# A change to a kernel

A Trainium2 kernel in raw Bass. Each change is traced through the code before it is run; then its result is given, and at the end why.

## The inputs

From the reference program:

~~~python
D_MODEL = 1024
BATCH = 1
SEQ = 256
DEPTH = 1
N_META = 16
CHUNK = 128
META_PAD = (-N_META) % CHUNK
RET_HEADS = 8
RET_DK = 64
RET_DV = 128
RET_QK_W = RET_HEADS * RET_DK
RET_V_W = RET_HEADS * RET_DV
MLA_HEADS = 8
MLA_Q_RANK = 384
MLA_KV_RANK = 256
MLA_NOPE = 64
MLA_ROPE = 32
MLA_DV = 64
MLA_QK = MLA_NOPE + MLA_ROPE
D_FF = ((-(-8 * D_MODEL // 3) + 255) // 256) * 256
ROPE_BASE = 10000.0
RMS_EPS = 1e-6
GN_EPS = 1e-5
SPLIT_SIZES = (RET_QK_W, RET_QK_W, RET_V_W, RET_V_W, MLA_Q_RANK, MLA_KV_RANK, MLA_ROPE, D_MODEL, D_MODEL)
SPLIT_IDX = tuple(int(s) for s in np.cumsum(SPLIT_SIZES)[:-1])
D_IN = int(sum(SPLIT_SIZES))
DEPTH_2 = 2
N_EVEN = (DEPTH_2 + 1) // 2
N_ODD = DEPTH_2 // 2
MIX_W = D_MODEL
A_WIDTH = MIX_W // 2
A_GROUPS = 8
A_GDIM = A_WIDTH // A_GROUPS
B_WIDTH = MIX_W // 2
B_HEADS = 8
B_HDIM = B_WIDTH // B_HEADS
QBLOCK = 128
C_HEADS = 4
C_V = MIX_W // C_HEADS
C_QK = C_V // 2
C_CHUNK = 128
CONV_W = 4
D_FF_2 = 4 * D_MODEL
EPS = 1e-6
def setup_inputs(seed=0):
    out = dict(first_inputs(seed))
    for name, value in second_inputs(seed + 1).items():
        if name != "x":
            out[name + "_2"] = value
    return out
def setup_inputs(seed=0):
    import zlib
    import numpy as np
    out = dict(_drawn_inputs(seed))
    spreads = {}
    factors = {'norm_mix_w': 2.985,
     'ret_gn_w': 6.405,
     'mla_q_norm_w': 8.0,
     'mla_kv_norm_w': 8.0,
     'norm_ffn_w': 3.245,
     'sg_ln_g_2': 3.972,
     'sg_ln_b_2': 8.0,
     'sb_q_norm_g_2': 5.48,
     'sb_k_norm_g_2': 5.459,
     'od_conv_b_2': 8.0,
     'od_i_b_2': 64.0,
     'od_out_norm_g_2': 3.643}
    for name, (base, spread) in spreads.items():
        noise = np.random.default_rng([zlib.crc32(name.encode()), seed]).standard_normal(out[name].shape)
        drawn = base * np.exp(spread * noise) if base else spread * noise
        out[name] = jnp.asarray(drawn.astype(out[name].dtype))
    for name, factor in factors.items():
        out[name] = (out[name] * factor).astype(out[name].dtype)
    return out
~~~

## The kernel

This version passes the check below. Parts that the changes do not touch are left out, as marked.

~~~python
from contextlib import ExitStack
import concourse.bass as bass
from concourse import mybir
F32 = mybir.dt.float32
F32R = mybir.dt.float32r
ALU = mybir.AluOpType
ACT = mybir.ActivationFunctionType
AX_X = mybir.AxisListType.X
P = 128
D = 1024
KT = D // P
S = 256
META = 16
L = S + META
HEADS = 8
D_FF, D_MLP = 2816, 4096
W_CHUNK = 2048
RING = 4
AHEAD = 2
EPS, GN_EPS = 1e-6, 1e-5
KEY_BLOCKS = [(0, 128), (128, 128), (256, 16)]
CONST_COLS = {}
_at = 0
for _name, _w in (("ident", 128), ("ones", 128), ("ones_half", 128), ("neg_tri", 128), ("neg_ones", 128),
                  ("rot_ret", 128), ("rot_mla", 96), ("cos_ret", L), ("sin_ret", L), ("cos_mla", L),
                  ("sin_mla", L), ("rel", 3 * S)):
    CONST_COLS[_name] = (_at, _w)
    _at += _w
N_CONST = _at
LATE_COLS = {}
_at = 0
# ... lines 32 to 34 left out
N_LATE = _at
PAR_COLS = {}
# ... lines 37 to 42 left out
N_PAR = _at
REGION = {"f1": 3200, "f2": 2176, "f3": 2112, "f4": 2112, "f5": 2048, "f6": 2304}
class Lane:
    def __init__(self, engine, sems, step):
        self.engine, self.sems, self.step = engine, sems, step
        self.base, self.here, self.i, self.per = {}, {}, None, {}
    def value(self, name):
        v = self.base.get(name, 0) + self.here.get(name, 0)
        return v if self.i is None or not self.per.get(name) else self.i * self.per[name] + v
    def post(self, ins, name):
        ins.then_inc(self.sems[name], 1)
        self.here[name] = self.here.get(name, 0) + 1
        self.engine.wait_ge(self.sems[name], self.value(name))
    def run(self, ins):
        self.post(ins, self.step)
    def enter(self, i, per):
        self.flush()
        self.i, self.per = i, per
    def leave(self, turns):
        assert self.here == {k: v for k, v in self.per.items() if v}, (self.here, self.per)
        for k, v in self.per.items():
            self.base[k] = self.base.get(k, 0) + v * turns
        self.here, self.i, self.per = {}, None, {}
    def flush(self):
        for k, v in self.here.items():
            self.base[k] = self.base.get(k, 0) + v
        self.here = {}
class Sems(dict):
    def __init__(self, make):
        super().__init__()
        self.make = make
    def __missing__(self, name):
        self[name] = self.make(name)
        return self[name]
def at(f, n, i):
    return f(n) if i is None else i * (f(n + RING) - f(n)) + f(n)
def plan_chunks(w):
    chunks, index = [], {}
    def add(name, *parts):
        index[name] = len(chunks)
        chunks.append(parts)
    def cols(ap, c0, width, kt=KT):
        v = ap.rearrange("(k p) n -> p k n", p=P)
        return (lambda m: v[:, :, c0:c0 + width]), kt, width
    def stripe(name, ap, c0, n, width=256, kt=KT):
        for j in range(n):
            add(f"{name}{j}", cols(ap, c0 + j * width, width, kt))
    w_in = w["w_in"][0]
    stripe("rq", w_in, 0, 2)
    stripe("rk", w_in, 512, 2)
    stripe("rv", w_in, 1024, 4)
    add("c0", cols(w_in, 3072, 256))
    add("c1", cols(w_in, 3328, 256))
    add("c2", cols(w_in, 3584, 160))
    stripe("rg", w_in, 2048, 4)
    stripe("gm", w_in, 4768, 4)
    stripe("uq", w["w_uq"][0], 0, 2, 384, 3)
    add("ukv", cols(w["w_uk"][0], 0, 512, 2), cols(w["w_uv"][0], 0, 512, 2))
    stripe("ro", w["w_ret_out"][0], 0, 4)
    stripe("gr", w_in, 3744, 4)
    stripe("mo", w["w_mla_out"][0], 0, 2, 512, 4)
    stripe("wo", w["w_o"][0], 0, 4)
    def hidden_stream(tag, n, up, down):
        for k in range(n):
            add(f"{tag}A{k}", *up(k))
            if k >= 1:
                add(f"{tag}B{k - 1}", *down(k - 1))
        add(f"{tag}B{n - 1}", *down(n - 1))
    def up_cols(ap, width):
        v = ap.rearrange("(k p) n -> p k n", p=P)
        return lambda k: ((lambda c: v[:, :, bass.ds(c * width, width)]), KT, width, k)
    def down_rows(ap, kt):
        v = ap.rearrange("(b k p) n -> b p k n", p=P, k=kt)
        return lambda k: ((lambda c: v[bass.ds(c, 1)].rearrange("b p k n -> (b p) k n")), kt, D, k)
    gate, upp = up_cols(w["w_ffn_gate"][0], 128), up_cols(w["w_ffn_up"][0], 128)
    half = w["w_ffn_down"][0]
    ffn_down = down_rows(half, 1)
    hidden_stream("ffn", D_FF // P, lambda k: (gate(k), upp(k)), lambda k: (ffn_down(k),))
    ev = w["ev_w_in_2"][0]
    stripe("sq", ev, 1024, 2)
    stripe("sk", ev, 1536, 2)
    stripe("sv", ev, 2048, 2)
    stripe("za", ev, 0, 4)
    stripe("eo", w["ev_w_out_2"][0], 0, 4)
    m1, m2 = up_cols(w["mlp_w1_2"][0], 256), down_rows(w["mlp_w2_2"][0], 2)
    hidden_stream("m0", D_MLP // 256, lambda k: (m1(k),), lambda k: (m2(k),))
    od = w["od_w_in_2"][0]
    add("gates", cols(od, 3072, 8))
    stripe("qk", od, 0, 4)
    stripe("ov", od, 1024, 4)
    stripe("og", od, 2048, 4)
    stripe("oo", w["od_w_out_2"][0], 0, 4)
    n1, n2 = up_cols(w["mlp_w1_2"][1], 256), down_rows(w["mlp_w2_2"][1], 2)
    hidden_stream("m1", D_MLP // 256, lambda k: (n1(k),), lambda k: (n2(k),))
    return chunks, index
def build(nc, w, params, consts, late, ln_gb, out):
    chunks, index = plan_chunks(w)
    landed, total = [], [0] * RING
    for n, parts in enumerate(chunks):
        total[n % RING] += 16 * len(parts)
        landed.append(total[n % RING])
    def width_of(n):
        return sum(p[1] * p[2] for p in chunks[n])
    with ExitStack() as ctx:
        def sb(name, shape, dt=F32):
            return ctx.enter_context(nc.sbuf_tensor(name, shape, dt))
        sems = Sems(lambda name: ctx.enter_context(nc.semaphore(name)))
        raw = sb("raw", [P, RING, W_CHUNK])
        whi = sb("whi", [P, RING, W_CHUNK], F32R)
        wlo = sb("wlo", [P, RING, W_CHUNK], F32R)
        x_all = sb("x_all", [P, KT, L])
        x2 = x_all[:, :, META:L]
# ... lines 155 to 162 left out
        proj = ctx.enter_context(nc.psum_tensor("proj", [P, 4, 512], F32))
        aux = ctx.enter_context(nc.psum_tensor("aux", [P, 4, 512], F32))
        def C(name):
            a, n = CONST_COLS[name]
            return cst[:, a:a + n]
        def V(name, j=0):
            a, _ = PAR_COLS[name]
            return par[:, a + j:a + j + 1]
        late_at = CONST_COLS["rot_ret"][0]
        def LC(name):
            a, n = LATE_COLS[name]
            return cst[:, late_at + a:late_at + a + n]
        def f(name, a, *dims):
            n = 1
            for d in dims:
                n *= d
            ap = reg[name][:, a:a + n]
            if len(dims) == 1:
                return ap
            if len(dims) == 2:
                return ap.rearrange("p (a b) -> p a b", a=dims[0])
            return ap.rearrange("p (a b c) -> p a b c", a=dims[0], b=dims[1])
        def W(part, n, off, kt, cols):
            t = (whi, wlo)[part]
            return t[:, n % RING, off:off + kt * cols].rearrange("p (k n) -> p k n", k=kt)
        def bc(ap, n):
            return ap[:, None, :].to_broadcast([ap.shape[0], n, ap.shape[1]])
# ... lines 190 to 199 left out
        preq, prek = f("f4", 0, 4, S), f("f4", 4 * S, 4, L)
        q_ret, k_ret = f("f3", 0, 4, S), f("f3", 4 * S, 4, L)
        rv_feat = f("f2", 0, 8, L)
        rv_tok = f("f1", 0, 3, D)
# ... lines 204 to 211 left out
        th_m = f("f5", 0, 8, S)
        q_all, q_pre = f("f1", 0, 8, S), f("f3", 0, 8, S)
        k_all = f("f2", 0, 8, L)
        v_feat = f("f6", 0, 4, L)
        v_tok = f("f4", 0, 3, 512)
        prob = f("f1", 2048, 2, 2, L)
        pt = f("f6", 0, 3, S)
        yr = f("f3", 0, 8, S)
        def o_mla(a):
            return f("f6", 768 + a * S, S) if a < 3 else f("f6", 1536, S)
        block = ctx.enter_context(nc.Block())
        FFN = dict(tag="ffn", n=D_FF // P, kt=1, k0=0)
        M0 = dict(tag="m0", n=D_MLP // 256, kt=2, k0=D_FF // P)
        M1 = dict(tag="m1", n=D_MLP // 256, kt=2, k0=D_FF // P + D_MLP // 256)
        loop_first = {d["tag"]: index[d["tag"] + "A0"] for d in (FFN, M0, M1)}
        in_loop = set()
        for d in (FFN, M0, M1):
            in_loop |= set(range(loop_first[d["tag"]], loop_first[d["tag"]] + 2 * d["n"]))
        order = {n: j for j, n in enumerate(m for m in range(len(chunks)) if m not in in_loop)}
        def ckv_split(a, k):
            flat = v[:, a, 3:8, :].rearrange("p k t -> p (k t)")
            return flat[:, k * L:(k + 1) * L]
        @block.sync
        def _(sp):
            def load(n, i=None):
                if n >= RING:
                    sp.wait_ge(sems["lo_ready"], at(lambda m: m - RING + 1, n, i))
                off = 0
                for part in chunks[n]:
                    src, kt, width = part[:3]
                    c = None if len(part) < 4 else (part[3] if i is None else i * 2 + part[3])
                    dst = raw[:, n % RING, off:off + kt * width].rearrange("p (k n) -> p k n", k=kt)
                    sp.dma_start(dst, src(c)).then_inc(sems[f"raw_landed{n % RING}"], 16)
                    off += kt * width
            x, meta = w["x"][0], w["meta_tokens"]
            sp.dma_start(cst[:, 0:P], consts[:, 0:P]).then_inc(sems["ident_in"], 16)
            sp.dma_start(x_tok[0:META, 0, :], meta).then_inc(sems["x_in"], 16)
            sp.dma_start(x_tok[META:P, 0, :], x[0:P - META, :]).then_inc(sems["x_in"], 16)
            sp.dma_start(x_tok[:, 1, :], x[P - META:2 * P - META, :]).then_inc(sems["x_in"], 16)
            sp.dma_start(x_tok[0:META, 2, :], x[S - META:S, :]).then_inc(sems["x_in"], 16)
            sp.dma_start(par[:, :], params).then_inc(sems["par_in"], 16)
            load(0)
            sp.dma_start(cst[:, P:N_CONST], consts[:, P:N_CONST]).then_inc(sems["const_in"], 16)
            def stream(d):
                g = loop_first[d["tag"]]
                for n in range(g, g + 3):
                    load(n)
                turns = (d["n"] - 2) // 2
                with sp.Fori(0, turns) as i:
                    for j in range(4):
                        load(g + 3 + j, i)
                load(g + 2 * d["n"] - 1)
            n = 1
            for d, tag in ((FFN, "ffn"), (M0, "m0"), (M1, "m1")):
                while n < loop_first[tag]:
                    load(n)
                    n += 1
                if tag == "ffn":
                    sp.wait_ge(sems["q_mla_roped"], 1)
                    sp.dma_start(cst[:, late_at:late_at + N_LATE], late).then_inc(sems["late_in"], 16)
                stream(d)
                n += 2 * d["n"]
                if tag == "ffn":
                    sp.wait_ge(sems["merged"], 1)
                    sp.dma_start(f("f6", 0, 8, P), w["sg_w_2"][0].rearrange("g t s -> t g s")).then_inc(sems["sg_in"], 16)
                    sp.dma_start(f("f6", 1024, 2, 512), ln_gb).then_inc(sems["sg_in"], 16)
            for j in range(4):
                c, b = j // 2 * 512, j % 2
                sp.wait_ge(sems["out_ready"], j + 1)
                sp.dma_start(out[0, b * P:(b + 1) * P, c:c + 512], f("f4", 512 * j, 512)).then_inc(sems["stored"], 16)
            sp.wait_ge(sems["stored"], 64)
        @block.tensor
        def _(pe):
            mm = nc.tensor.matmul
            def split_mm(o, w_of, x_of, kt, first=True, last=True, skip=False, gate=None):
                ins = None
                for k in range(kt):
                    if gate:
                        gate(k)
                    for j, (a, b) in enumerate(((0, 0), (0, 1), (1, 0))):
                        ins = mm(o, w_of(a, k), x_of(b, k), start=first and k == 0 and j == 0,
                                 stop=last and k == kt - 1 and j == 2, skip_group_check=skip)
                return ins
            def read_out(name):
                pe.wait_ge(sems["proj_free"], order[index[name]] + 1)
            def begin(n):
                pe.wait_ge(sems["lo_ready"], n + 1)
                m = order[n]
                if m >= 2:
                    pe.wait_ge(sems["proj_free"], m - 1)
                return m, 2 * (m % 2)
            def finish(ins):
                ins.then_inc(sems["chunk_used"], 1)
            def by_pair(norm_no):
                def gate(k):
                    if k % 2 == 0:
                        pe.wait_ge(sems["u_ready"], 4 * norm_no + k // 2 + 1)
                return gate
            def project(name, blocks=2, src=u, t0=0, t=L, kt=KT, width=256, m=P, step=P, off=0, gate=None):
                n = index[name]
                _, b = begin(n)
                for j in range(blocks):
                    ins = split_mm(proj[0:m, b + j, 0:t],
                                   lambda a, k: W(a, n, off, kt, width)[:, k, j * step:j * step + m],
                                   lambda a, k: src[:, a, k, t0:t0 + t], kt, gate=gate if j == 0 else None)
                finish(ins)
            def project_tokens(name, width=256, gate=None):
                n = index[name]
                _, b = begin(n)
                for j in range(2):
                    ins = split_mm(proj[:, b + j, 0:width],
                                   lambda a, k: u[:, a, k, META + j * P:META + (j + 1) * P],
                                   lambda a, k: W(a, n, 0, KT, width)[:, k, :], KT, gate=gate if j == 0 else None)
                finish(ins)
            def sum_squares(tokens, norm_no, per_token=False, second=False):
                pe.wait_ge(sems["sq_ready"], 4 * norm_no + 4)
                for e, squares in enumerate((sq_of(tokens), f("f3", 0, KT, S)) if second else (sq_of(tokens),)):
                    for k in range(KT):
                        ins = mm(aux[:, e, 0:tokens], C("ones"), squares[:, k, :], start=k == 0, stop=k == KT - 1)
                    if per_token:
                        for b in range(2):
                            for k in range(KT):
                                ins = mm(aux[:, 2, 2 * e + b:2 * e + b + 1], squares[:, k, b * P:(b + 1) * P], C("ones")[:, 0:1],
                                         start=k == 0, stop=k == KT - 1)
                ins.then_inc(sems["sumsq"], 1)
            def sq_of(tokens):
                return sq if tokens == L else f("f2", 0, KT, S)
            pe.wait_ge(sems["ident_in"], 16)
            pe.wait_ge(sems["x_in"], 64)
            for k in range(KT):
                bank = (proj if k < 4 else aux)[:, k % 4, :]
                for b, (t, m) in enumerate(KEY_BLOCKS):
                    ins = nc.tensor.transpose(bank[:, t:t + m], x_tok[0:m, b, k * P:(k + 1) * P], C("ident")[0:m, 0:m])
                ins.then_inc(sems["x_turned"], 1)
            pe.wait_ge(sems["x_ready"], 2)
            project("rq0", t0=META, t=S, gate=by_pair(0))
            pe.wait_ge(sems["const_in"], 16)
            pe.wait_ge(sems["x_ready"], KT)
            sum_squares(L, 0)
            project("rq1", t0=META, t=S)
            project("rk0")
            read_out("rq1")
            pe.wait_ge(sems["rms_ready"], 1)
            for j in range(2):
                ins = mm(aux[:, j, :], C("rot_ret"), preq[:, 2 * j:2 * j + 2, :], start=True, stop=True)
            ins.then_inc(sems["q_rotated"], 1)
            project("rk1")
            project("rv0")
            read_out("rk1")
            pe.wait_ge(sems["q_roped"], 1)
            for j in range(4):
# ... lines 363 to 367 left out
            project("c0", t0=META, t=S)
            for b, (t, m) in enumerate(KEY_BLOCKS):
                for hh in range(2):
                    j = 2 * b + hh
# ... lines 372 to 386 left out
            def ret_scores(h):
                b, p0 = 2 * (h % 2), 64 * (h % 2)
                if h >= 2:
                    pe.wait_ge(sems["o_ready"], h - 1)
                for j, (t, m) in enumerate(KEY_BLOCKS):
                    o = aux[:, b, j * S:(j + 1) * S] if j < 2 else aux[0:m, b + 1, 0:S]
                    ins = mm(o, k_ret[p0:p0 + 64, h // 2, t:t + m], q_ret[p0:p0 + 64, h // 2, :], start=True, stop=True)
                ins.then_inc(sems["ret_scores"], 1)
            def ret_values(h):
                pe.wait_ge(sems["sd_ready"], h + 1)
                for j, (t, m) in enumerate(KEY_BLOCKS):
                    ins = mm(aux[:, 2 * (h % 2) + 1, S:2 * S], rv_tok[0:m, j, h * P:(h + 1) * P], sd[0:m, h % 2, j, :],
                             start=j == 0, stop=j == 2)
                ins.then_inc(sems["ret_out"], 1)
# ... lines 401 to 419 left out
            def query_chunk(j):
                n = index[f"uq{j}"]
                _, b = begin(n)
                for q in range(4):
                    ins = split_mm(proj[0:96, b + q // 2, (q % 2) * S:(q % 2 + 1) * S],
                                   lambda a, k: W(a, n, 0, 3, 384)[:, k, 96 * q:96 * q + 96],
                                   lambda a, k: v[:, a, k, :], 3)
                finish(ins)
# ... lines 428 to 461 left out
            def mla_scores(h):
                if h:
                    pe.wait_ge(sems["mla_exp"], h)
                for b in range(2):
                    ins = mm(aux[:, b, 0:L], q_all[0:96, h, b * P:(b + 1) * P], k_all[0:96, h, :], start=True, stop=True)
                ins.then_inc(sems["mla_scores"], 1)
            def mla_turn(h):
                pe.wait_ge(sems["prob_ready"], h + 1)
                if h:
                    pe.wait_ge(sems["o_mla_ready"], h)
                for j, (t, m) in enumerate(KEY_BLOCKS):
                    for b in range(2):
                        o = aux[:, 2, j * S + b * P:j * S + (b + 1) * P] if j < 2 else aux[0:m, 3, b * P:(b + 1) * P]
                        ins = nc.tensor.transpose(o, prob[:, h % 2, b, t:t + m], C("ident"))
                ins.then_inc(sems["prob_turned"], 1)
            def mla_values(h):
                pe.wait_ge(sems["pt_ready"], h + 1)
                p0 = 64 * (h % 2)
                for j, (t, m) in enumerate(KEY_BLOCKS):
                    ins = mm(aux[p0:p0 + 64, 3, S:2 * S], v_tok[0:m, j, 64 * h:64 * h + 64], pt[0:m, j, :],
                             start=j == 0, stop=j == 2)
                ins.then_inc(sems["mla_out"], 1)
            mla_scores(0)
            for h in range(HEADS):
# ... lines 486 to 488 left out
                if h < 4:
                    if h == 0:
                        pe.wait_ge(sems["y_ret_ready"], 1)
                    project(f"ro{h}", src=v, t=S)
                else:
                    project(f"gr{h - 4}", t0=META, t=S)
# ... lines 495 to 505 left out
            for c in range(4):
                project(f"wo{c}", src=v, t=S)
            def hidden_layer(d, norm_no):
                tag, n_h, kt, k0 = d["tag"], d["n"], d["kt"], d["k0"]
                g = loop_first[tag]
                def up(n, k, i=None, gate=None):
                    pe.wait_ge(sems["lo_ready"], at(lambda m: m + 1, n, i))
                    if k0 + k >= 2:
                        pe.wait_ge(sems["hidden_val"], k0 + k - 1 if i is None else i * 2 + (k0 + k - 1))
                    for j in range(2):
                        first_gate = gate if j == 0 else None
                        if tag == "ffn":
                            ins = split_mm(proj[:, 2 * (k % 2) + j, 0:S], lambda a, q: W(a, n, 1024 * j, KT, P)[:, q, :],
                                           lambda a, q: u[:, a, q, META:L], KT, gate=first_gate)
                        else:
                            ins = split_mm(proj[:, 2 * (k % 2) + j, 0:S], lambda a, q: W(a, n, 0, KT, 256)[:, q, j * P:(j + 1) * P],
                                           lambda a, q: u[:, a, q, META:L], KT, gate=first_gate)
                    finish(ins)
                def down(n, k, i=None, first=False, last=False):
                    pe.wait_ge(sems["lo_ready"], at(lambda m: m + 1, n, i))
                    pe.wait_ge(sems["hidden_ready"], k0 + k + 1 if i is None else i * 2 + (k0 + k + 1))
                    for q in range(kt):
                        for j in range(8):
                            ins = None
                            for s, (a, b) in enumerate(((0, 0), (0, 1), (1, 0))):
                                ins = mm(aux[:, j // 2, (j % 2) * S:(j % 2 + 1) * S],
                                         W(a, n, 0, kt, D)[:, q, j * P:(j + 1) * P], v[:, b, 2 * (k % 2) + q, :],
                                         start=first and q == 0 and s == 0 and j % 2 == 0,
                                         stop=last and q == kt - 1 and s == 2, skip_group_check=True)
                            if last and q == kt - 1 and j in (1, 3, 5):
                                ins.then_inc(sems["down_bank"], 1)
                    finish(ins)
                pe.wait_ge(sems["proj_free"], order[g - 1] if order[g - 1] % 2 else order[g - 1] + 1)
                up(g, 0, gate=by_pair(norm_no))
                sum_squares(S, norm_no)
                pe.wait_ge(sems["proj_free"], order[g - 1] + 1)
                up(g + 1, 1)
                pe.wait_ge(sems["rms_ready"], norm_no + 1)
                down(g + 2, 0, first=True)
                with pe.Fori(0, (n_h - 2) // 2) as i:
                    up(g + 3, 2, i)
                    down(g + 4, 1, i)
                    up(g + 5, 3, i)
                    down(g + 6, 2, i)
                down(g + 2 * n_h - 1, n_h - 1, last=True)
            hidden_layer(FFN, 1)
            pe.wait_ge(sems["hidden_val"], M0["k0"])
            project("sq0", t0=META, t=S, gate=by_pair(2))
            sum_squares(S, 2, per_token=True, second=True)
            for name in ("sq1", "sk0", "sk1"):
                project(name, t0=META, t=S)
            pe.wait_ge(sems["rms_ready"], 3)
            for j in range(2):
                pe.wait_ge(sems["sb_sq_ready"], j + 1)
                for q in range(2):
                    ins = mm(aux[:, 2 * j + q, :], C("ones_half"), f("f1", 0, 4, S)[:, 2 * q:2 * q + 2, :] if j == 0
                             else f("f1", 1024, 4, S)[:, 2 * q:2 * q + 2, :], start=True, stop=True)
                ins.then_inc(sems["sb_sumsq"], 1)
            project_tokens("sv0")
            project_tokens("sv1")
            pe.wait_ge(sems["sg_in"], 32)
# ... lines 567 to 570 left out
            pe.wait_ge(sems["sg_t_ready"], 1)
            sb_q, sb_k, sb_v = f("f3", 0, 4, S), f("f3", 1024, 4, S), f("f5", 0, 2, 512)
            def sb_scores(a):
                if a:
                    pe.wait_ge(sems["sb_out_ready"], a)
                for e in range(2):
                    p0 = 64 * e
                    mm(aux[:, e, 0:S], sb_k[p0:p0 + 64, a, 0:P], sb_q[p0:p0 + 64, a, :], start=True, stop=True)
                    ins = mm(aux[:, e, S:S + P], sb_k[p0:p0 + 64, a, P:S], sb_q[p0:p0 + 64, a, P:S], start=True, stop=True)
                ins.then_inc(sems["sb_scores"], 1)
            def sb_suffix(a):
                pe.wait_ge(sems["sb_soft"], a + 1)
                soft = f("f2", 768, 2, 384)
                for e in range(2):
                    mm(aux[:, 2 + e, 0:S], C("neg_tri"), soft[:, e, 0:S], start=True, stop=False, skip_group_check=True)
                    mm(aux[:, 2 + e, P:S], C("neg_ones"), soft[:, e, S:S + P], start=False, stop=True, skip_group_check=True)
                    ins = mm(aux[:, 2 + e, S:S + P], C("neg_tri"), soft[:, e, S:S + P], start=True, stop=True)
                ins.then_inc(sems["sb_suffix"], 1)
            def sb_values(a):
                pe.wait_ge(sems["sb_attn"], a + 1)
                attn = f("f2", 768, 2, 384)
                for e in range(2):
                    h = 2 * a + e
                    o = aux[64 * e:64 * e + 64, 0, :]
                    mm(o[:, 0:S], sb_v[:, 0, 64 * h:64 * h + 64], attn[:, e, 0:S], start=True, stop=False, skip_group_check=True)
                    ins = mm(o[:, P:S], sb_v[:, 1, 64 * h:64 * h + 64], attn[:, e, S:S + P], start=False, stop=True,
                             skip_group_check=True)
                ins.then_inc(sems["sb_out"], 1)
            read_out("sv1")
# ... lines 600 to 613 left out
            ya = f("f1", 2048, 2, 512)
            for q in range(4):
                for b in range(2):
                    ins = nc.tensor.transpose(aux[:, 2 + q // 2, (q % 2) * S + b * P:(q % 2) * S + (b + 1) * P],
                                              ya[:, b, q * P:(q + 1) * P], C("ident"))
            ins.then_inc(sems["ya_turned"], 1)
            pe.wait_ge(sems["y_even_ready"], 1)
            for c in range(4):
                project(f"eo{c}", src=v, t=S)
            hidden_layer(M0, 3)
            pe.wait_ge(sems["hidden_val"], M1["k0"])
            project_tokens("gates", 8, gate=by_pair(4))
            sum_squares(S, 4, per_token=True)
            project("qk0", t0=META, t=S)
            pe.wait_ge(sems["gates_ready"], 1)
            for j in range(2):
                for b in range(2):
                    ins = nc.tensor.transpose(aux[0:4, 1 + j, b * P:(b + 1) * P], gat[:, 8 * b + 4 * j:8 * b + 4 * j + 4], C("ident"))
            ins.then_inc(sems["gates_turned"], 1)
            project("qk1", t0=META, t=S)
            rows = f("f6", 1536, 3, S)
            pe.wait_ge(sems["rows_ready"], 1)
            for b in range(2):
                ins = nc.tensor.transpose(aux[:, 0, 4 * b:4 * b + 4], rows[0:4, 0, b * P:(b + 1) * P], C("ident")[0:4, 0:4])
            ins.then_inc(sems["a_turned"], 1)
            project("qk2", t0=META, t=S)
# ... lines 640 to 644 left out
            pe.wait_ge(sems["a_cols_ready"], 1)
            oqk = f("f3", 0, 8, S)
            ov = f("f5", 0, 2, D)
            osd = f("f6", 384, 384)
            oh = f("f1", 0, 8, S)
            for h in range(4):
# ... lines 651 to 654 left out
                pick = LC("pick_head")[0:4, h * P:(h + 1) * P]
                mm(aux[:, 1, 0:S], pick, rows[0:4, 1, :], start=True, stop=True)
                mm(aux[:, 1, S:2 * S], pick, rows[0:4, 2, :], start=True, stop=True).then_inc(sems["o_scores"], 1)
                project(f"og{h}", t0=META, t=S)
                pe.wait_ge(sems["osd_ready"], h + 1)
                mm(aux[:, 2, 0:S], C("ones"), osd[:, 0:S], start=True, stop=False, skip_group_check=True)
                mm(aux[:, 2, P:S], C("ones"), osd[:, S:S + P], start=False, stop=True,
                   skip_group_check=True).then_inc(sems["o_den"], 1)
                for j in range(2):
                    c = 256 * h + 128 * j
                    mm(aux[:, 3, j * S:(j + 1) * S], ov[:, 0, c:c + P], osd[:, 0:S], start=True, stop=False, skip_group_check=True)
                    ins = mm(aux[:, 3, j * S + P:(j + 1) * S], ov[:, 1, c:c + P], osd[:, S:S + P], start=False, stop=True,
                             skip_group_check=True)
                ins.then_inc(sems["o_num"], 1)
            pe.wait_ge(sems["oh_sq_ready"], 1)
            osq = f("f2", 0, 8, S)
            for h in range(4):
                for j in range(2):
                    ins = mm(aux[:, h, 0:S], C("ones"), osq[:, 2 * h + j, :], start=j == 0, stop=j == 1)
            ins.then_inc(sems["oh_sumsq"], 1)
            pe.wait_ge(sems["y_odd_ready"], 1)
# ... lines 676 to 688 left out
        def _(eng):
            act = nc.scalar.activation
            A = Lane(eng, sems, "act_step")
            done = [0]
            def split(n, i=None):
                eng.wait_ge(sems[f"raw_landed{n % RING}"], at(lambda m: landed[m], n, i))
                if n >= RING:
                    eng.wait_ge(sems["chunk_used"], at(lambda m: m - RING + 1, n, i))
                wd = width_of(n)
                A.post(act(whi[:, n % RING, 0:wd], raw[:, n % RING, 0:wd], ACT.Copy), "hi_ready")
            def pump(n):
                while done[0] <= min(n + AHEAD, len(chunks) - 1):
                    split(done[0])
                    done[0] += 1
            def root(src, dst, scale, eps_ap, name):
                A.post(act(dst, src, ACT.Sqrt, bias=eps_ap, scale=scale), name)
            def read_out(name):
                eng.wait_ge(sems["proj_free"], order[index[name]] + 1)
# ... lines 707 to 716 left out
            A.post(act(small[:, 4:20], par[:, PAR_COLS["decay_f"][0]:PAR_COLS["decay_f"][0] + 16], ACT.Exp), "lg_ready")
            eng.wait_ge(sems["sumsq"], 1)
            root(aux[:, 0, 0:L], r_all[:, 0, :], 1.0 / D, eps, "root_ready")
            for name in ("rq0", "rq1", "rk0", "rk1", "rv0", "rv1", "rv2", "rv3", "c0", "c1", "c2"):
# ... lines 721 to 754 left out
            def soft(h):
                eng.wait_ge(sems["neg_max"], h + 1)
                for b in range(2):
                    ins = act(prob[:, h % 2, b, :], aux[:, b, 0:L], ACT.Exp, bias=nb[:, b:b + 1], scale=96.0 ** -0.5,
                              accum_out=sums[:, b:b + 1])
                    if b == 0:
                        A.run(ins)
                A.post(ins, "mla_exp")
# ... lines 763 to 778 left out
            A.post(act(v[:, 0, :, :], yr, ACT.Copy, scale=0.5), "merged_hi")
            def norm(source, gain, norm_no, per_token=False, second=False):
                for c in range(4):
                    if isinstance(source, str):
# ... lines 783 to 796 left out
                    A.post(ins, "sq_ready")
                eng.wait_ge(sems["sumsq"], norm_no + 1)
                if per_token:
                    A.run(act(r_tok, aux[:, 2, 0:2], ACT.Sqrt, bias=eps, scale=1.0 / D))
                root(aux[:, 0, 0:S], r_all[:, 0, 0:S], 1.0 / D, eps, "root_ready")
            def hidden_layer(d):
                tag, n_h, k0 = d["tag"], d["n"], d["k0"]
                g = loop_first[tag]
                def step(n, k, i=None):
                    if i is None:
                        pump(n)
                    else:
                        split(n + AHEAD, i)
                    if k is None:
                        return
                    kk = (lambda c: k0 + k + c if i is None else i * 2 + (k0 + k + c))
                    def buffer_free():
                        if k >= 1:
                            eng.wait_ge(sems["chunk_used"], at(lambda m: m, g + 2 * k - 1, i))
                    if tag == "ffn":
                        eng.wait_ge(sems["ffn_gate_scaled"], kk(1))
                        A.post(act(proj[:, 2 * (k % 2), 0:S], f("f1", 0, S), ACT.Tanh, scale=0.5), "ffn_gate_tanh")
                        eng.wait_ge(sems["hidden_val"], kk(1))
                        buffer_free()
                        A.post(act(v[:, 0, 2 * (k % 2), :], f("f1", 256, S), ACT.Copy), "hidden_hi")
                    else:
                        eng.wait_ge(sems["hidden_val"], kk(1))
                        buffer_free()
                        A.post(act(v[:, 0, 2 * (k % 2):2 * (k % 2) + 2, :], f("f1", 512, 2, S), ACT.Copy), "hidden_hi")
                step(g, 0)
                turns = (n_h - 2) // 2
                with eng.Fori(0, turns) as i:
                    A.enter(i, {"hi_ready": 4, "hidden_hi": 2, "ffn_gate_tanh": 2 if tag == "ffn" else 0})
                    step(g + 1, 1, i)
                    step(g + 2, None, i)
                    step(g + 3, 2, i)
                    step(g + 4, None, i)
                A.leave(turns)
                done[0] += 4 * turns
                step(g + 2 * n_h - 3, n_h - 1)
                pump(g + 2 * n_h - 2)
                pump(g + 2 * n_h - 1)
# ... lines 839 to 916 left out
        def _(eng):
            ve = nc.vector
            B = Lane(eng, sems, "dve_step")
            done = [0]
            free = [0]
            def tt(o, a, b, op):
                return ve.tensor_tensor(o, a, b, op)
            def stt(o, a, s, b, op0, op1):
                return ve.scalar_tensor_tensor(out=o, in0=a, scalar=s, in1=b, op0=op0, op1=op1)
            def ts(o, a, s, op, s2=None, op2=None):
                return ve.tensor_scalar(o, a, s, s2, op) if op2 is None else ve.tensor_scalar(o, a, s, s2, op, op2)
            def split(n, i=None):
                eng.wait_ge(sems["hi_ready"], at(lambda m: m + 1, n, i))
                wd = width_of(n)
                s = n % RING
                B.post(tt(wlo[:, s, 0:wd], raw[:, s, 0:wd], whi[:, s, 0:wd].bitcast(F32), ALU.subtract), "lo_ready")
            def pump(n):
                while done[0] <= min(n + AHEAD, len(chunks) - 1):
                    split(done[0])
                    done[0] += 1
            def arrive(name):
                n = index[name]
                pump(n)
                eng.wait_ge(sems["chunk_used"], n + 1)
                return 2 * (order[n] % 2)
            def freed(ins):
                B.post(ins, "proj_free")
            def hi32(ap):
                return ap.bitcast(F32)
# ... lines 946 to 952 left out
            eng.wait_ge(sems["par_in"], 16)
            def lo_pair(c, gain, norm_no, x=x2, t0=META):
                for k in (2 * c, 2 * c + 1):
                    eng.wait_ge(sems["u_hi"], 8 * norm_no + k + 1)
                    ins = stt(u[:, 1, k, t0:L], x[:, k, :], gain(k), hi32(u[:, 0, k, t0:L]), ALU.mult, ALU.subtract)
                    if k % 2 == 0:
                        B.run(ins)
                B.post(ins, "u_ready")
# ... lines 961 to 1023 left out
            def decay_arg(h):
                B.run(ts(dec[:, 0:2, :], rel[:, 0:2, :], lgf[:, h:h + 1], ALU.mult))
                B.run(ts(dec[0:META, 2, :], rel[0:META, 2, :], lgf[0:META, h:h + 1], ALU.mult))
                B.run(stt(dec[:, 0:2, :], rel[:, 0:2, :], lgb[:, h:h + 1], dec[:, 0:2, :], ALU.mult, ALU.min))
                B.post(stt(dec[0:META, 2, :], rel[0:META, 2, :], lgb[0:META, h:h + 1], dec[0:META, 2, :], ALU.mult, ALU.min), "dec_arg")
# ... lines 1029 to 1050 left out
            def query_part(j):
                pb = arrive(f"uq{j}")
                src = proj[0:96, pb:pb + 2, :].rearrange("p a (b t) -> p (a b) t", b=2)
                freed(tt(q_pre[0:96, 4 * j:4 * j + 4, :], src, bc(r_all[0:96, 1, 0:S], 4), ALU.mult))
# ... lines 1055 to 1094 left out
            def soft_max(h):
                eng.wait_ge(sems["mla_scores"], h + 1)
                B.run(ve.reduce_max(mx, aux[:, 0:2, 0:L], AX_X))
                B.post(ts(nb, mx, -(96.0 ** -0.5), ALU.mult), "neg_max")
                eng.wait_ge(sems["mla_exp"], h + 1)
                B.run(ve.reciprocal(rs, sums))
                for b in range(2):
                    ins = ts(prob[:, h % 2, b, :], prob[:, h % 2, b, :], rs[:, b:b + 1], ALU.mult)
                    if b == 0:
                        B.run(ins)
                B.post(ins, "prob_ready")
# ... lines 1106 to 1130 left out
            for c in range(2):
                b = arrive(f"mo{c}")
                t = th_m[:, 4 * c:4 * c + 4, :]
                freed(stt(t, t, 1.0, proj[:, b:b + 2, :].rearrange("p a (b t) -> p (a b) t", b=2), ALU.add, ALU.mult))
            B.post(tt(yr, yr, th_m, ALU.add), "merged")
            eng.wait_ge(sems["merged_hi"], 1)
            B.post(stt(v[:, 1, :, :], yr, 0.5, hi32(v[:, 0, :, :]), ALU.mult, ALU.subtract), "merged_ready")
            def add_blocks(name, gain, norm_no):
                for c in range(4):
                    b = arrive(f"{name}{c}")
                    t = x2[:, 2 * c:2 * c + 2, :]
                    freed(tt(t, t, proj[:, b:b + 2, 0:S], ALU.add))
                    if c:
                        lo_pair(c - 1, gain, norm_no)
                lo_pair(3, gain, norm_no)
            rms = r_all[:, 0, 0:S]
            def norm_scale(norm_no, per_token=False):
                eng.wait_ge(sems["root_ready"], norm_no + 3)
                if per_token:
                    B.run(ve.reciprocal(r_tok, r_tok))
                B.post(ve.reciprocal(rms, rms), "rms_ready")
            def hidden_layer(d, no, gain=None, norm_no=None):
                tag, n_h, k0 = d["tag"], d["n"], d["k0"]
                g = loop_first[tag]
                def step(n, k, i=None):
                    if i is None:
                        pump(n)
                    else:
                        split(n + AHEAD, i)
                    if k is None:
                        return
                    kk = (lambda c: k0 + k + c if i is None else i * 2 + (k0 + k + c))
                    eng.wait_ge(sems["chunk_used"], at(lambda m: m + 1, n, i))
                    b, slot = 2 * (k % 2), 2 * (k % 2)
                    if tag == "ffn":
                        g0, hid = f("f1", 0, S), f("f1", 256, S)
                        B.post(tt(g0, proj[:, b, 0:S], rms, ALU.mult), "ffn_gate_scaled")
                        eng.wait_ge(sems["ffn_gate_tanh"], kk(1))
                        B.run(stt(g0, proj[:, b, 0:S], 1.0, g0, ALU.add, ALU.mult))
                        B.post(tt(hid, g0, proj[:, b + 1, 0:S], ALU.mult), "hidden_val")
                        eng.wait_ge(sems["hidden_hi"], kk(1))
                        B.post(tt(v[:, 1, slot, :], hid, hi32(v[:, 0, slot, :]), ALU.subtract), "hidden_ready")
                    else:
                        rl, hid = f("f1", 0, 2, S), f("f1", 512, 2, S)
                        B.run(ts(rl, proj[:, b:b + 2, 0:S], 0.0, ALU.max))
                        B.post(tt(hid, rl, rl, ALU.mult), "hidden_val")
                        eng.wait_ge(sems["hidden_hi"], kk(1))
                        B.post(tt(v[:, 1, slot:slot + 2, :], hid, hi32(v[:, 0, slot:slot + 2, :]), ALU.subtract), "hidden_ready")
                step(g, 0)
                turns = (n_h - 2) // 2
                with eng.Fori(0, turns) as i:
                    B.enter(i, {"lo_ready": 4, "hidden_val": 2, "hidden_ready": 2, "dve_step": 2,
                                "ffn_gate_scaled": 2 if tag == "ffn" else 0})
                    step(g + 1, 1, i)
                    step(g + 2, None, i)
                    step(g + 3, 2, i)
                    step(g + 4, None, i)
                B.leave(turns)
                done[0] += 4 * turns
                step(g + 2 * n_h - 3, n_h - 1)
                pump(g + 2 * n_h - 2)
                pump(g + 2 * n_h - 1)
                if tag != "ffn":
                    B.run(tt(rms, rms, rms, ALU.mult))
                for c in range(4):
                    if c < 3:
                        eng.wait_ge(sems["down_bank"], 3 * no + c + 1)
                    else:
                        eng.wait_ge(sems["chunk_used"], g + 2 * n_h)
                    t = f("f1", 512 * (c % 2), 2, S)
                    B.run(stt(t, auxh[:, 2 * c:2 * c + 2, :], 0.5 if tag == "ffn" else 1.0, bc(rms, 2), ALU.mult, ALU.mult))
                    pair = x2[:, 2 * c:2 * c + 2, :]
                    B.post(tt(pair, pair, t, ALU.add), "final_ready" if tag == "m1" else "x_new")
                    if gain and c:
                        lo_pair(c - 1, gain, norm_no)
                if gain:
                    lo_pair(3, gain, norm_no)
# ... lines 1208 to 1240 left out
            B.post(ins, "sb_qk_ready")
            def per_token(name, dst, width=256):
                b = arrive(name)
                for j in range(2):
                    ins = ts(dst(j), proj[:, b + j, 0:width], r_tok[:, j:j + 1], ALU.mult)
                    if j == 0:
                        B.run(ins)
                freed(ins)
# ... lines 1249 to 1325 left out
            def conv(c):
                for k in range(KT // 4 * c, KT // 4 * (c + 1)):
                    o = conv_out[:, k, :]
                    B.run(ts(o, conv_in[:, k, 0:S], V("conv_w", k), ALU.mult, V("conv_b", k), ALU.add))
                    for q in range(1, 4):
                        ins = stt(o, conv_in[:, k, q:q + S], V("conv_w", 8 * q + k), o, ALU.mult, ALU.add)
                        if q < 3 or k < KT - 1:
                            B.run(ins)
                return ins
# ... lines 1335 to 1381 left out
def host_constants():
    import numpy as np
    def rope(half, rows):
        inv = np.float32(10000.0) ** (-np.arange(half, dtype=np.float32) / np.float32(half))
        ang = np.arange(L, dtype=np.float32)[None, :] * inv[rows % half][:, None]
        return np.cos(ang), np.sin(ang)
    def rotation(size, starts, half):
        m = np.zeros((P, size), np.float32)
        for s in starts:
            for j in range(half):
                m[s + half + j, s + j] = -1.0
                m[s + j, s + half + j] = 1.0
        return m
# ... lines 1395 to 1402 left out
    parts = {"ident": np.eye(P), "ones": one, "ones_half": half_block, "neg_tri": -np.tril(one), "neg_ones": -one,
             "rot_ret": rotation(P, (0, 64), 32), "rot_mla": rotation(96, (64,), 16), "cos_ret": cr, "sin_ret": sr,
             "cos_mla": cos_m, "sin_mla": sin_m, "rel": rel.reshape(P, 3 * S)}
# ... lines 1406 to 1413 left out
def packed_vectors(a):
    import numpy as np
    def col(x):
        return np.reshape(x, (-1, P)).T
    def rows(x):
        return np.broadcast_to(np.reshape(x, (1, -1)), (P, np.size(x)))
    parts = {"norm_mix": col(a["norm_mix_w"]), "gn": col(a["ret_gn_w"]), "q_norm": col(a["mla_q_norm_w"]),
# ... lines 1421 to 1423 left out
             "sb_q": col(np.tile(np.ravel(a["sb_q_norm_g_2"]), 2)), "sb_k": col(np.tile(np.ravel(a["sb_k_norm_g_2"]), 2)),
# ... lines 1425 to 1429 left out
_WHOLE = ["x", "meta_tokens", "w_in", "w_ret_out", "w_uq", "w_uk", "w_uv", "w_mla_out", "w_o", "w_ffn_gate", "w_ffn_up",
          "w_ffn_down", "mlp_w1_2", "mlp_w2_2", "ev_w_in_2", "ev_w_out_2", "sg_w_2", "od_w_in_2", "od_w_out_2"]
def kernel(**inputs):
# ... lines 1433 to 1439 left out
    def give(name, a):
        a = _np.ascontiguousarray(a)
        arrays[f"in_{name}_dram"] = a
        return nc.dram_tensor(f"in_{name}_dram", a.shape, _mybir.dt.from_np(a.dtype), kind="ExternalInput").ap()
# ... lines 1444 to 1448 left out
    out = nc.dram_tensor("out_0_dram", (1, S, D), _mybir.dt.float32, kind="ExternalOutput").ap()
# ... lines 1450 to 1453 left out
~~~

## The check

Each version is built for the chip and then run in the instruction-level simulator with its race detector on. The run must end, and the outputs must be finite and agree with the reference within bounds. A version can fail by a data race, a semaphore race, a deadlock, NaN or inf, wrong values, a read of memory that it has not written, or a refusal by the build. The simulator fills memory that was never written with NaN and refuses most reads of bytes that still belong to an earlier tile.

## Change 1, to the kernel above

~~~diff
--- before.py
+++ after.py
@@ -16,7 +16,7 @@
 D_FF, D_MLP = 2816, 4096
 W_CHUNK = 2048
 RING = 4
-AHEAD = 2
+AHEAD = 3
 EPS, GN_EPS = 1e-6, 1e-5
 KEY_BLOCKS = [(0, 128), (128, 128), (256, 16)]
 CONST_COLS = {}
@@ -137,9 +137,10 @@
     return chunks, index
 def build(nc, w, params, consts, late, ln_gb, out):
     chunks, index = plan_chunks(w)
+    in_halves = index[f"ffnB{D_FF // P - 1}"]
     landed, total = [], [0] * RING
     for n, parts in enumerate(chunks):
-        total[n % RING] += 16 * len(parts)
+        total[n % RING] += 32 if n == in_halves else 16 * len(parts)
         landed.append(total[n % RING])
     def width_of(n):
         return sum(p[1] * p[2] for p in chunks[n])
@@ -241,7 +242,9 @@
                     src, kt, width = part[:3]
                     c = None if len(part) < 4 else (part[3] if i is None else i * 2 + part[3])
                     dst = raw[:, n % RING, off:off + kt * width].rearrange("p (k n) -> p k n", k=kt)
-                    sp.dma_start(dst, src(c)).then_inc(sems[f"raw_landed{n % RING}"], 16)
+                    for rows in ((0, P),) if n != in_halves else ((0, P // 2), (P // 2, P)):
+                        rows = slice(*rows)
+                        sp.dma_start(dst[rows], src(c)[rows]).then_inc(sems[f"raw_landed{n % RING}"], 16)
                     off += kt * width
             x, meta = w["x"][0], w["meta_tokens"]
             sp.dma_start(cst[:, 0:P], consts[:, 0:P]).then_inc(sems["ident_in"], 16)
@@ -251,6 +254,7 @@
             sp.dma_start(x_tok[0:META, 2, :], x[S - META:S, :]).then_inc(sems["x_in"], 16)
             sp.dma_start(par[:, :], params).then_inc(sems["par_in"], 16)
             load(0)
+            load(1)
             sp.dma_start(cst[:, P:N_CONST], consts[:, P:N_CONST]).then_inc(sems["const_in"], 16)
             def stream(d):
                 g = loop_first[d["tag"]]
@@ -261,7 +265,7 @@
                     for j in range(4):
                         load(g + 3 + j, i)
                 load(g + 2 * d["n"] - 1)
-            n = 1
+            n = 2
             for d, tag in ((FFN, "ffn"), (M0, "m0"), (M1, "m1")):
                 while n < loop_first[tag]:
                     load(n)
@@ -305,6 +309,8 @@
             def by_pair(norm_no):
                 def gate(k):
                     if k % 2 == 0:
+                        if norm_no and k:
+                            square_pair(k // 2 - 1, norm_no)
                         pe.wait_ge(sems["u_ready"], 4 * norm_no + k // 2 + 1)
                 return gate
             def project(name, blocks=2, src=u, t0=0, t=L, kt=KT, width=256, m=P, step=P, off=0, gate=None):
@@ -323,12 +329,19 @@
                                    lambda a, k: u[:, a, k, META + j * P:META + (j + 1) * P],
                                    lambda a, k: W(a, n, 0, KT, width)[:, k, :], KT, gate=gate if j == 0 else None)
                 finish(ins)
-            def sum_squares(tokens, norm_no, per_token=False, second=False):
-                pe.wait_ge(sems["sq_ready"], 4 * norm_no + 4)
-                for e, squares in enumerate((sq_of(tokens), f("f3", 0, KT, S)) if second else (sq_of(tokens),)):
+            def square_pair(c, norm_no, tokens=S):
+                pe.wait_ge(sems["sq_ready"], 4 * norm_no + c + 1)
+                for k in (2 * c, 2 * c + 1):
+                    ins = mm(aux[:, 0, 0:tokens], C("ones"), sq_of(tokens)[:, k, :], start=k == 0, stop=k == KT - 1,
+                             skip_group_check=True)
+                return ins
+            def sum_squares(norm_no, per_token=False, second=False):
+                ins = square_pair(3, norm_no)
+                if second:
                     for k in range(KT):
-                        ins = mm(aux[:, e, 0:tokens], C("ones"), squares[:, k, :], start=k == 0, stop=k == KT - 1)
-                    if per_token:
+                        ins = mm(aux[:, 1, 0:S], C("ones"), f("f3", 0, KT, S)[:, k, :], start=k == 0, stop=k == KT - 1)
+                if per_token:
+                    for e, squares in enumerate((sq_of(S), f("f3", 0, KT, S)) if second else (sq_of(S),)):
                         for b in range(2):
                             for k in range(KT):
                                 ins = mm(aux[:, 2, 2 * e + b:2 * e + b + 1], squares[:, k, b * P:(b + 1) * P], C("ones")[:, 0:1],
@@ -347,7 +360,9 @@
             project("rq0", t0=META, t=S, gate=by_pair(0))
             pe.wait_ge(sems["const_in"], 16)
             pe.wait_ge(sems["x_ready"], KT)
-            sum_squares(L, 0)
+            for c in range(4):
+                ins = square_pair(c, 0, L)
+            ins.then_inc(sems["sumsq"], 1)
             project("rq1", t0=META, t=S)
             project("rk0")
             read_out("rq1")
@@ -537,7 +552,7 @@
                     finish(ins)
                 pe.wait_ge(sems["proj_free"], order[g - 1] if order[g - 1] % 2 else order[g - 1] + 1)
                 up(g, 0, gate=by_pair(norm_no))
-                sum_squares(S, norm_no)
+                sum_squares(norm_no)
                 pe.wait_ge(sems["proj_free"], order[g - 1] + 1)
                 up(g + 1, 1)
                 pe.wait_ge(sems["rms_ready"], norm_no + 1)
@@ -551,7 +566,7 @@
             hidden_layer(FFN, 1)
             pe.wait_ge(sems["hidden_val"], M0["k0"])
             project("sq0", t0=META, t=S, gate=by_pair(2))
-            sum_squares(S, 2, per_token=True, second=True)
+            sum_squares(2, per_token=True, second=True)
             for name in ("sq1", "sk0", "sk1"):
                 project(name, t0=META, t=S)
             pe.wait_ge(sems["rms_ready"], 3)
@@ -623,7 +638,7 @@
             hidden_layer(M0, 3)
             pe.wait_ge(sems["hidden_val"], M1["k0"])
             project_tokens("gates", 8, gate=by_pair(4))
-            sum_squares(S, 4, per_token=True)
+            sum_squares(4, per_token=True)
             project("qk0", t0=META, t=S)
             pe.wait_ge(sems["gates_ready"], 1)
             for j in range(2):
@@ -1140,9 +1155,7 @@
                     b = arrive(f"{name}{c}")
                     t = x2[:, 2 * c:2 * c + 2, :]
                     freed(tt(t, t, proj[:, b:b + 2, 0:S], ALU.add))
-                    if c:
-                        lo_pair(c - 1, gain, norm_no)
-                lo_pair(3, gain, norm_no)
+                    lo_pair(c, gain, norm_no)
             rms = r_all[:, 0, 0:S]
             def norm_scale(norm_no, per_token=False):
                 eng.wait_ge(sems["root_ready"], norm_no + 3)
~~~

### Trace

1. Hunks in order.
- `AHEAD` 2→3: reach of `pump` and of `split(n + AHEAD, i)` over the four-slot ring.
- `in_halves` = `ffnB21`: its `raw_landed` share becomes 32.
- `load`: that chunk goes as two 64-row DMAs, 16 each.
- `load(1)` moves ahead of the constants; `n` starts at 2.
- `by_pair`: `square_pair` inside the gate for norms 1 to 5.
- `square_pair` / `sum_squares`: aux bank 0 built pair by pair; `second` uses bank 1, `per_token` bank 2.
- Norm 0: four `square_pair` calls with L, then `sumsq`.
- Three call sites drop the token argument.
- `add_blocks`: `lo_pair(c)` follows its own add.

2. Ring safety. `split(n)` waits `chunk_used >= n - 3`, so chunks up to n-4 are done before `whi[n % 4]` is written. DVE writes `wlo` after `hi_ready`, later still. `load(n)` waits `lo_ready >= n - 3`, so raw of n-4 has been read by both. None of these waits depends on AHEAD; overwriting is ruled out.

3. Does reaching one further make a cycle? In `pump(n)`, ACT now splits n+3, which needs `chunk_used >= n`, that is chunk n-1 finished. DVE at `arrive(n)` has already seen chunk n-1. ACT enters `pump(n)` before its work for chunk n; where its non-loop work sits is in left-out lines, so only the printed places can be traced.

4. FFN loop, indices relative to g. A0=0, A1=1, B0=2, A2=3, B1=4, in general A_k=2k-1 and B_k=2k+2, with B21=43. Before the loop `pump(g)` reaches g+3, so `done` is g+4. Trip 0 splits g+4 (needs chunk g used), g+5 (g+1), g+6 (g+2=B0) and g+7 (g+3=A2). B0 needs `hidden_ready` 1, posted in `step(g, 0)`, and `rms_ready`, already posted. A2 needs `hidden_val` 1. Trip 1 begins with g+8, needing B1, which needs `hidden_ready` 2; ACT's `hidden_hi` for k=1 was issued in trip 0. Middle trips repeat this two hidden blocks later. No cycle appears.

5. Counts at the loop end. `turns` = 10; the last trip splits g+40 to g+43. `done` = g+4+40 = g+44, exactly the first chunk after the stream. Then `step(g+41, 21)` splits g+44 and the two pumps split g+45 and g+46. The last needs `chunk_used >= g+43`, B20 finished, needing `hidden_ready` for k=20, posted in the last trip. Per trip `hi_ready` and `lo_ready` still rise by 4, so `leave` agrees.

6. Landing values. `at` for n=g+7 steps by `landed[g+11] - landed[g+7]` = 32, since A chunks have two parts. At trip 9 it asks for `landed[g+7] + 288`. The actual total is eight A chunks (256) plus B21. With one DMA that would be 16 short; with two halves it is 32 and the total matches. g+4 and g+6 step over B chunks by 16 up to g+42; g+5 steps over A chunks up to g+41. SP's loop loads g+3 to g+42, and `load(g + 2 * d["n"] - 1)` loads g+43 statically, so the Python comparison with `in_halves` fires there. The halves cover rows 0:64 and 64:128 of both sides with shape [rows,1,1024], so the whole destination is written.

7. Trip width. `width_of(g+7)` is 2048, but B21 fills only 1024 columns. Is the upper half unwritten, or still another's? The same slot held A20 at g+39, 2048 wide, landed and waited on earlier. ACT and DVE read stale finite weights there; PE's readers of g+39 are finished by `chunk_used >= g+40`. `down` reads only `W(a, n, 0, 1, D)`, the lower 1024 columns. The next load, g+47, waits `lo_ready >= g+44`. Neither NaN nor a race results.

8. M0 and M1: every chunk has one part and 2048 columns. Seven turns split g+4 to g+31; for M1 g+31 is `len(chunks) - 1`, so `pump` ends there and no index runs off. `landed[m + RING]` reaches g+11 at most.

9. SP order. `load(1)` needs no wait, and chunks 2 and 3 follow the constants. Before FFN, SP waits for `q_mla_roped`; now `pump(wo1)` rather than `pump(wo2)` needs chunk g. The query ropes precede attention, `merged` and `wo`. After FFN the wait is for `merged`, also earlier. These close with the printed PE order, where `wo` comes after all heads.

10. `square_pair` in the gate. At k=2,4,6 pairs 0,1,2 are issued, and `sum_squares` issues pair 3: k=0..7, start at 0, stop at 7. The proj group stays open in another bank; the Trainium skill's PSUM page confines `first_mm` clearing to the bank holding the output, so neither group clears the other.

11. Is aux bank 0 free that early? For norms 2 and 4 it holds the down-projection. DVE reads `auxh[:, 2c:2c+2, :]`, bank c by the down layout, under `B.run`, then posts `x_new`. ACT can square pair 0 only from the new x; the posting lines in `norm` are partly left out, but `sq_ready` of pair 0 follows x pair 0. PE then writes bank 0 while DVE reads banks 1 to 3: different banks. Banks 1 and 2 are written only after `sq_ready` 4*norm+4, when all four pairs exist. For norm 1, bank 0's last score use ended with `mla_exp` and the prob work before `merged_ready`; for norm 3, `y_even_ready` precedes `eo`.

12. Readers afterwards. Root reads bank 0 after `sumsq`, still incremented once per norm: explicitly for norm 0, and by the surviving line in `sum_squares`. `down(g+2, 0)` overwrites bank 0 after `rms_ready`. For norm 2, `second` writes bank 1 before the per-token columns, whose four targets 0 to 3 in bank 2 are unchanged.

13. Gate progress. At k=2 PE wants `sq_ready` 4n+1, then `u_ready` 4n+2. ACT's pair 0 does not depend on that PE group finishing. For norm 0 the old wait on 4 becomes waits 1 to 4, and `C("ones")` is after `const_in`.

14. `lo_pair(c)` directly after the add waits `u_hi` 8n+2c+1 and +2. ACT's pair c needs only block c of x, signalled by `freed`, plus its pump for that chunk, which needs the preceding one used. DVE has both behind it. If ACT in `norm` ran one pair late this would lock, but those lines are partly left out and nothing printed says so.

15. Weighing. The riskiest new access is the loop's last split taking B21; the 32 in `landed` with the two half DMAs closes it, and A20's leftover columns keep it finite. The early write to aux bank 0 is closed by `x_new` after the read of bank c. The remaining risk is ACT's unseen pump placement against the stronger `chunk_used` wait. The forecast is that the version should pass.

Verdict before the run: it passes the check (chance of passing: 81 in 100).

### Result

The version passed the check.

## Why change 1 passed

A near version deadlocked:

~~~text
DeadlockException: Deadlock detected!
simulate(): machine quiescent with 6 timeline(s) still parked — deadlock:
  Core 0: SP waits for DVE, DVE waits for ACT, ACT waits for SP.
  The program has branches, so an instruction said to be still to come may never run.
  Core 0: SP is stuck at I-201 (DMACopy, kernel.py:244): lo_ready (Sem108) is 79 and must be >= 80. DVE I-7384 (TensorTensor, kernel.py:935) adds 1 on each pass of its loop, and DVE is stuck in that loop at I-7435; 50 more instructions would add to it.
[cut]
~~~

From that version to this one:

~~~diff
--- before.py
+++ after.py
@@ -138,7 +138,8 @@
 def build(nc, w, params, consts, late, ln_gb, out):
     chunks, index = plan_chunks(w)
+    in_halves = index[f"ffnB{D_FF // P - 1}"]
     landed, total = [], [0] * RING
     for n, parts in enumerate(chunks):
-        total[n % RING] += 16 * len(parts)
+        total[n % RING] += 32 if n == in_halves else 16 * len(parts)
         landed.append(total[n % RING])
     def width_of(n):
@@ -242,5 +243,7 @@
                     c = None if len(part) < 4 else (part[3] if i is None else i * 2 + part[3])
                     dst = raw[:, n % RING, off:off + kt * width].rearrange("p (k n) -> p k n", k=kt)
-                    sp.dma_start(dst, src(c)).then_inc(sems[f"raw_landed{n % RING}"], 16)
+                    for rows in ((0, P),) if n != in_halves else ((0, P // 2), (P // 2, P)):
+                        rows = slice(*rows)
+                        sp.dma_start(dst[rows], src(c)[rows]).then_inc(sems[f"raw_landed{n % RING}"], 16)
                     off += kt * width
             x, meta = w["x"][0], w["meta_tokens"]
~~~

The easiest place to break was the last FFN trip. With `AHEAD = 3`, `split(n + AHEAD, i)` reaches g+7 on trip 0 and g+43, `ffnB21`, on trip 9. `at` extrapolates `landed` linearly from `f(n + RING) - f(n)`, which is 32 here, so ACT waits for `landed[g+7] + 288`. Real arrivals after g+7 are eight A chunks (256) plus B21. The line `total[n % RING] += 32 if n == in_halves else 16 * len(parts)` and the two 64-row DMAs make that 288.

The near version sent B21 as one DMA: 272, 16 short. The chunks before the FFN number 36, so g = 36 and B21 is chunk 79. The message shows `lo_ready` at 79, meaning chunks 0 to 78 are split, with DVE still in its loop. SP wants 80, the wait of `load(83)`, the next load into slot 3. ACT waits for SP, likely on `raw_landed3`; that part of the message is cut.

With `AHEAD = 2` the loop stopped at g+42 and B21 was split by a static `pump` with its exact `landed` value. The deciding rule, that a loop wait must not ask for more than the count reachable on that trip, comes from the code.

The trace in hindsight. The forecast was right, and step 6 decided it: it recounted 288 against 256 plus B21 and named the shortfall of 16 that the near version's message bears out. Step 7 correctly found that the columns beyond B21's 1024 hold A20's old weights, which `down` never reads.

Steps 3, 11 and 14 leaned on left-out lines: ACT's pump placement, the `sq_ready` posting in `norm`, and its pair order. The pass settles, for this schedule in the simulator, the open doubts of steps 3 and 14 about a lock through ACT. A chip run was not run.

To carry over. When a look-ahead inside a hardware loop is lengthened and its waits are extrapolated linearly, recount the last trip's target against the increments actually issued, especially where the reach now includes a chunk with a different number of DMAs.
